# Two-layer hybrid transformer trunk: gated feed-forward blocks around three attention types

A Trainium2 kernel in Tile, and a series of changes to it. Each change is traced through the code, then its result is given.

The kernel runs two layers of ffn, mix and ffn over 512 tokens, with the 1024 features held as eight chunks of 128 partitions. TensorE computes each projection as three passes over hi and lo splits, into PSUM banks of the tags "m", "s", "t" and "o"; VectorE, ScalarE and GpSimd do the norms, softmax and splits. In mix, a front generator emits one head's scores and softmax, a back generator emits the transposes and weighted values of the front before it, and a queue of items emits projections and other side work. The function period interleaves the three by an order string and then drains front, back and queue. Tracked reads and writes on each tile, the slot counts of each tag, and matmuls kept in program order constrain the execution order.

## The inputs

The reference program's inputs, by name, type and shape:

~~~text
x: float32 [1, 512, 1024]
positions: int32 [1, 512]
ffn1_norm: float32 [2, 1024]
ffn1_wg: float32 [2, 1024, 2816]
ffn1_wu: float32 [2, 1024, 2816]
ffn1_wd: float32 [2, 2816, 1024]
mix_norm: float32 [2, 1024]
w_in: float32 [2, 1024, 2290]
mla_q_norm: float32 [2, 192]
mla_kv_norm: float32 [2, 128]
mla_w_uq: float32 [2, 192, 576]
mla_w_ukv: float32 [2, 128, 768]
nsa_pe_k: float32 [2, 32, 64]
nsa_pe_v: float32 [2, 32, 64]
nsa_phi_k1: float32 [2, 2048, 64]
nsa_phi_k2: float32 [2, 64, 64]
nsa_phi_v1: float32 [2, 2048, 64]
nsa_phi_v2: float32 [2, 64, 64]
diff_lq1: float32 [2, 32]
diff_lk1: float32 [2, 32]
diff_lq2: float32 [2, 32]
diff_lk2: float32 [2, 32]
diff_sub_norm: float32 [2, 64]
w_out: float32 [2, 1024, 1024]
ffn2_norm: float32 [2, 1024]
ffn2_wg: float32 [2, 1024, 2816]
ffn2_wu: float32 [2, 1024, 2816]
ffn2_wd: float32 [2, 2816, 1024]
final_norm: float32 [1024]
~~~

## The kernel

This version passes the check below.

~~~python
import math
from itertools import islice
from contextlib import ExitStack
import concourse.bass as bass
import concourse.tile as tile
from concourse import mybir
from concourse._compat import with_exitstack
F32 = mybir.dt.float32
F32R = mybir.dt.float32r
BF16 = mybir.dt.bfloat16
I32 = mybir.dt.int32
AF = mybir.ActivationFunctionType
ALU = mybir.AluOpType
AX = mybir.AxisListType
P = 128
T = 512
NT = T // P
D = 1024
KD = D // P
DFF = 2816
KF = DFF // P
L = 2
EPS = 1e-6
NB = 17
WPAD = 2 * (T + 32)
A_SCALE = 96.0 ** -0.5
B_SCALE = 64.0 ** -0.5
C_SCALE = 32.0 ** -0.5
INV_A = [float.fromhex(v) for v in (
    "0x1.0000000000000p+0", "0x1.c2ef780000000p-2", "0x1.8d27600000000p-3", "0x1.5dc95a0000000p-4",
    "0x1.3411900000000p-5", "0x1.0f53860000000p-6", "0x1.ddee9e0000000p-8", "0x1.a4ee400000000p-9",
    "0x1.72ba420000000p-10", "0x1.46831a0000000p-11", "0x1.1f91f00000000p-12", "0x1.fa8b860000000p-14",
    "0x1.be21880000000p-15", "0x1.88ec200000000p-16", "0x1.5a0f4e0000000p-17", "0x1.30c94e0000000p-18")]
INV_B = [float.fromhex(v) for v in (
    "0x1.0000000000000p+0", "0x1.8d27600000000p-3", "0x1.3411900000000p-5", "0x1.ddee9e0000000p-8",
    "0x1.72ba420000000p-10", "0x1.1f91f00000000p-12", "0x1.be21880000000p-15", "0x1.5a0f4e0000000p-17")]
INV_C = [float.fromhex(v) for v in (
    "0x1.0000000000000p+0", "0x1.3411900000000p-5", "0x1.72ba420000000p-10", "0x1.be21880000000p-15")]
T_POS = [(0, 0), (1, 0), (2, 0), (1, 384)]
C_ID, C_ONE, C_BLK, C_MSK, C_CM, C_C01, C_FRQ, C_SGN, C_END = 0, 128, 256, 384, 512, 640, 768, 771, 774
@with_exitstack
def tile_hybrid_trunk(ctx: ExitStack, tc: tile.TileContext, I, out, dbg=None):
    nc = tc.nc
    pe, ve, sc, gp, sy = nc.tensor, nc.vector, nc.scalar, nc.gpsimd, nc.sync
    cp = ctx.enter_context(tc.tile_pool(name="cp", bufs=1))
    wp = ctx.enter_context(tc.tile_pool(name="wp", bufs=1))
    bp = ctx.enter_context(tc.tile_pool(name="bp", bufs=1))
    tp = ctx.enter_context(tc.tile_pool(name="tp", bufs=1))
    sp = ctx.enter_context(tc.tile_pool(name="sp", bufs=1))
    pp = ctx.enter_context(tc.tile_pool(name="pp", bufs=1, space=bass.MemoryType.PSUM))
    dp = ctx.enter_context(tc.tile_pool(name="dp", bufs=1, space=bass.MemoryType.DRAM))
    uid = [0]
    def nm(s):
        uid[0] += 1
        return f"{s}_{uid[0]}"
    BANKS = {"m": 3, "s": 2, "t": 2, "o": 1}
    ALL = "mstmstmo"
    turn = [0]
    def psum(tags, shape=(P, T)):
        turn[0] += 1
        tag = tags[turn[0] % len(tags)]
        return pp.tile(list(shape), F32, tag=tag, name=nm("ps" + tag), bufs=BANKS[tag])
    def btile(dt=F32R, shape=(P, 2, T)):
        return bp.tile(list(shape), dt, tag="b", name=nm("b"), bufs=NB)
    PAIRS = {"qk": 8, "pt": 4}
    def pair(tag, dt=F32R):
        return bp.tile([P, 2, T], dt, tag=tag, name=nm(tag), bufs=PAIRS[tag])
    def tmp(dt=F32, shape=(P, T)):
        return tp.tile(list(shape), dt, tag="t", name=nm("t"), bufs=6)
    def wide():
        return tp.tile([P, 1280], F32, tag="pn", name=nm("pn"), bufs=4)
    def two():
        w = wide()
        return w[:, 0:T], w[:, T:2 * T]
    def loaded(src):
        t = tp.tile([P, T], F32, tag="xin", name=nm("xin"), bufs=2)
        sy.dma_start(t, src)
        return t
    def small(shape, tag, dt=F32, bufs=2):
        return sp.tile(list(shape), dt, tag=tag, name=nm(tag), bufs=bufs)
    def f32(ap):
        return ap.bitcast(F32) if ap.dtype == F32R else ap
    def split(src, hi, lo, scale=None, eng=ve):
        if scale is None:
            sc.copy(hi, src)
            return eng.tensor_tensor(lo, src, f32(hi), op=ALU.subtract)
        sc.mul(hi, src, scale)
        return eng.scalar_tensor_tensor(lo, src, scale, f32(hi), op0=ALU.mult, op1=ALU.subtract)
    def weight_tiles():
        return (wp.tile([P, 8 * P], F32, tag="raw", name=nm("raw"), bufs=2),
                wp.tile([P, 2, WPAD], F32R, tag="whl", name=nm("whl"), bufs=3))
    def weights(src, rows=P, cols=8 * P, eng=gp):
        raw, hl = weight_tiles()
        sy.dma_start(raw[:rows, :cols], src)
        split(raw[:rows, :cols], hl[:rows, 0, :cols], hl[:rows, 1, :cols], eng=eng)
        return hl
    def move(dst, src):
        return sy.dma_start(f32(dst), f32(src))
    PASS = ((0, 0), (0, 1), (1, 0))
    def mm3(ps, pairs, first=True, last=True):
        n = len(pairs)
        for k, (w, x) in enumerate(pairs):
            for j, (a, b) in enumerate(PASS):
                pe.matmul(ps, w(a), x(b), start=first and k == 0 and j == 0, stop=last and k == n - 1 and j == 2)
    def rsqrt(ps, mul, r):
        n = ps.shape[1]
        ms, y = tmp()[:, :n], tmp()[:, :n]
        sc.activation(y, ps, AF.Ln, bias=epst, scale=mul)
        ve.tensor_scalar(ms, ps, mul, EPS, op0=ALU.mult, op1=ALU.add)
        sc.activation(y, y, AF.Exp, scale=-0.5)
        ve.scalar_tensor_tensor(r, y, -0.5, y, op0=ALU.mult, op1=ALU.mult)
        ve.tensor_tensor(r, r, ms, op=ALU.mult)
        ve.scalar_tensor_tensor(r, r, 1.5, y, op0=ALU.add, op1=ALU.mult)
        return r
    sc.preload_act_table_set("natural_log_exp_and_others")
    gains = cp.tile([P, 3 * L + 1, KD], F32, name="gains")
    sy.dma_start(gains, I["gains"])
    x0 = [t[:, j] for t in [btile(F32) for _ in range(KD // 2)] for j in range(2)]
    w0 = [weight_tiles() for _ in range(2)]
    H = 4 * P
    for p in range(2):
        for m in range(4 * p, 4 * p + 4):
            sy.dma_start(x0[m], I["xT"][:, m])
            if m % 4 == 0:
                for j in range(2):
                    sy.dma_start(w0[j][0][:, p * H:(p + 1) * H], I["ffn1_gu"][0, 0, j, :, p * H:(p + 1) * H])
    zero = cp.tile([P, T], BF16, name="zero")
    gp.memset(zero, 0.0)
    pz = psum("m")
    for _ in range(10):
        pe.matmul(pz, zero[:, :P], zero, start=True, stop=True)
    cst = cp.tile([P, C_END], F32, name="cst")
    sy.dma_start(cst, I["consts"])
    ident = cst[:, C_ID:C_ID + P]
    ones = cst[:, C_ONE:C_ONE + P]
    blk = cst[:, C_BLK:C_BLK + P]
    cmask = cst[:, C_CM:C_CM + P].rearrange("p (i c) -> p i c", i=NT)
    c01 = cst[:, C_C01:C_C01 + P].rearrange("p (i c) -> p i c", i=NT)
    idb = cp.tile([P, P], BF16, name="idb")
    mskb = cp.tile([P, 2 * P], BF16, name="mskb")
    gp.tensor_copy(idb, ident)
    for j in range(2):
        gp.tensor_copy(mskb[:, j * P:(j + 1) * P], cst[:, C_MSK:C_MSK + P])
    epst = cp.tile([P, 1], F32, name="epst")
    gp.memset(epst, EPS)
    xs = [I["xT"]]
    POOLED = (1, 3, 6)
    class Normed:
        def __init__(self, gi, final=False):
            self.gi, self.final, self.hl, self.acc = gi, final, [], None
            if xs[-1] is not I["xT"] or gi:
                xs.append(dp.tile([P, KD, T], F32, name=nm("xs")))
            self.keep = xs[-1]
        def take(self, m, x, eng=sc):
            if self.keep is not I["xT"] and not self.final:
                sy.dma_start(self.keep[:, m], x)
            if not self.final:
                t = btile()
                split(x, t[:, 0], t[:, 1], gains[:, self.gi, m:m + 1])
                self.hl.append(t)
            sq = tmp()
            if eng is sc:
                sc.activation(sq, x, AF.Square)
                if self.final and m in POOLED:
                    gp.tensor_scalar(x, x, gains[:, self.gi, m:m + 1], None, op0=ALU.mult)
            else:
                eng.tensor_tensor(sq, x, x, op=ALU.mult)
            if self.acc is not None:
                gp.tensor_tensor(sq, sq, self.acc, op=ALU.add)
            self.acc = sq
        def place(self, m):
            if not self.final:
                return tmp()
            if m % 2 == 0:
                self.pair = btile(F32)
            self.hl.append(self.pair[:, m % 2])
            return self.hl[-1]
        def begin(self, part):
            self.sum = psum(ALL)[:, part]
            pe.matmul(self.sum, ones, self.acc[:, part], start=True, stop=False)
        def end(self, x, part):
            n = part.stop - part.start
            sq = tmp()[:, part]
            sc.activation(sq, x[:, part], AF.Square)
            pe.matmul(self.sum, ones, sq, start=False, stop=True)
            rs = rsqrt(self.sum, 1.0 / D, small([P, T], "rstd")[:, part])
            for m in range(0, KD, 2):
                o = wide()[:, :2 * n].rearrange("p (m t) -> p m t", m=2)
                for j in range(2):
                    if m + j in POOLED:
                        gp.tensor_tensor(o[:, j], self.hl[m + j][:, part], rs, op=ALU.mult)
                    else:
                        ve.scalar_tensor_tensor(o[:, j], self.hl[m + j][:, part], gains[:, self.gi, m + j:m + j + 1], rs, op0=ALU.mult, op1=ALU.mult)
                sy.dma_start(out[:, m:m + 2, part], o)
        def total(self, product, tags="o"):
            self.sum = psum(tags)
            product(self.sum, ones, self.acc, start=True, stop=True)
    tabs = dp.tile([3, 2, P, T], F32, name="tabs")
    def rotary():
        pos_i = tmp(I32)
        sy.dma_start(pos_i, I["positions"].broadcast_to([P, T]))
        pos = tmp()
        ve.tensor_copy(pos, pos_i)
        c1 = 6.28125
        c2 = float.fromhex("0x1.fb4p-10")
        c3 = 2 * math.pi - c1 - c2
        for g in range(3):
            n, r = two()
            ve.tensor_scalar(r, pos, cst[:, C_FRQ + g:C_FRQ + g + 1], None, op0=ALU.mult)
            ve.tensor_scalar(n, r, 1.0 / (2 * math.pi), 12582912.0, op0=ALU.mult, op1=ALU.add)
            ve.tensor_scalar(n, n, -12582912.0, None, op0=ALU.add)
            for c in (c1, c2, c3):
                ve.scalar_tensor_tensor(r, n, -c, r, op0=ALU.mult, op1=ALU.add)
            ve.tensor_scalar(r, r, 3.1415925, -3.1415925, op0=ALU.min, op1=ALU.max)
            s, h = two()
            sc.activation(s, r, AF.Sin)
            sc.activation(h, r, AF.Sin, scale=0.5)
            ve.tensor_scalar(s, s, cst[:, C_SGN + g:C_SGN + g + 1], None, op0=ALU.mult)
            ve.tensor_tensor(h, h, h, op=ALU.mult)
            ve.tensor_scalar(h, h, -2.0, 1.0, op0=ALU.mult, op1=ALU.add)
            sy.dma_start(tabs[g, 0], h)
            sy.dma_start(tabs[g, 1], s)
    last_silu = [None]
    def ffn(l, xn, wgu, wd, nxt, hook=None, begin=None):
        rs = None
        hs = []
        for f in range(KF):
            if f == 4 and hook:
                hook()
            pss = []
            for j in range(2):
                if f == 0 and begin:
                    pss = begin(xn, psum(ALL), psum(ALL))
                    break
                w = weights(wgu[l, f, j], eng=ve)
                pj = psum(ALL)
                mm3(pj, [((lambda a, k=k: w[:, a, k * P:(k + 1) * P]), (lambda b, k=k: xn.hl[k][:, b])) for k in range(KD)])
                pss.append(pj)
            if rs is None:
                xn.total(pe.matmul, ALL)
                rs = rsqrt(xn.sum, 1.0 / D, small([P, T], "rstd"))
            g, u = two()
            ve.tensor_tensor(g, pss[0], rs, op=ALU.mult)
            last_silu[0] = sc.activation(g, g, AF.Silu)
            ve.tensor_tensor(u, pss[1], rs, op=ALU.mult)
            gp.tensor_tensor(u, u, g, op=ALU.mult)
            ht = pair("qk") if f < 8 else pair("pt") if f < 12 else btile()
            split(u, ht[:, 0], ht[:, 1])
            hs.append(ht)
        if nxt.final:
            with tc.issue_after(last_silu[0].ins):
                sc.preload_act_table_set("natural_log_exp_and_others")
        for m in range(KD):
            x = loaded(xn.keep[:, m])
            xo = nxt.place(m)
            ends = nxt.final and m == KD - 1
            ws = []
            for part in (slice(0, T // 2), slice(T // 2, T)) if ends else (slice(0, T),):
                py = psum(ALL)[:, part]
                for c0 in range(0, KF, 8):
                    n = min(8, KF - c0)
                    if c0 // 8 == len(ws):
                        ws.append(weights(wd[l, m, :, c0 * P:(c0 + n) * P], cols=n * P, eng=ve))
                    w = ws[c0 // 8]
                    mm3(py, [((lambda a, k=k: w[:, a, k * P:(k + 1) * P]),
                              (lambda b, k=k: hs[c0 + k][:, b, part])) for k in range(n)],
                        first=c0 == 0, last=c0 + n == KF)
                if ends:
                    nxt.begin(part)
                ve.scalar_tensor_tensor(xo[:, part], py, 0.5, x[:, part], op0=ALU.mult, op1=ALU.add)
                if ends:
                    nxt.end(xo, part)
            if not ends:
                nxt.take(m, xo)
    def begin(xn, *pss):
        for k in range(KD):
            xn.take(k, x0[k], gp)
            for j in range(2):
                raw, hl = w0[j]
                if k % 4 == 0:
                    c = slice(k * P, k * P + H)
                    split(raw[:, c], hl[:, 0, c], hl[:, 1, c])
                mm3(pss[j], [((lambda a: hl[:, a, k * P:(k + 1) * P]), (lambda b: xn.hl[k][:, b]))], k == 0, k == KD - 1)
        return pss
    SWAP16 = [(i + 16) % 32 for i in range(32)]
    SWAP8 = [i + 8 if i < 8 else i - 8 if i < 16 else i for i in range(32)]
    SWAP4 = [i + 4 if i < 4 else i - 4 if i < 8 else i for i in range(32)]
    def rope(src, cos, sin, swap, r0=0, r1=P, eng=gp):
        t, sw = tmp()[r0:r1], tmp()[r0:r1]
        ve.stream_shuffle(sw, src, swap)
        ve.tensor_tensor(t, src, cos[r0:r1], op=ALU.mult)
        eng.tensor_tensor(sw, sw, sin[r0:r1], op=ALU.mult)
        eng.tensor_tensor(t, t, sw, op=ALU.add)
        return t
    def tables(g, by):
        t = btile(F32)
        for j in range(2):
            gp.tensor_tensor(t[:, j], loaded(tabs[g, j]), by, op=ALU.mult)
        return t[:, 0], t[:, 1]
    def mm(*args, **kw):
        return tc.keep_in_program_order(pe.matmul(*args, **kw))
    def mm3y(ps, pairs):
        n = len(pairs)
        for k, (w, x) in enumerate(pairs):
            for j, (a, b) in enumerate(PASS):
                mm(ps, w(a), x(b), start=k == j == 0, stop=k == n - 1 and j == 2)
                yield
    def turn_tile(dst, src, idn):
        return tc.keep_in_program_order(pe.transpose(dst, src, idn))
    def scores(passes, out):
        w = wide()
        pn = [w[:, 0:128], w[:, 128:384], w[:, 384:768], w[:, 768:1280]]
        sm = small([P, NT], "sm", bufs=4)
        for tiles in ((1, 0), (2,), (3,)):
            bank = psum("s")
            m = P * len(tiles)
            part, c = {}, 0
            for i in tiles:
                n = (i + 1) * P
                part[i] = bank[:, c:c + n]
                for j, (q, k) in enumerate(passes):
                    mm(part[i], q[:, i * P:n], k[:, :n], start=i == tiles[0] and j == 0, stop=False, skip_group_check=True)
                c += n
            d = tiles[0] * P
            mm(bank[:, d:d + m], idb, mskb[:, :m], start=False, stop=True, skip_group_check=True)
            for i in tiles:
                nmx = small([P, 1], "nmx", bufs=8)
                ve.reduce_max(nmx, part[i], axis=AX.X, negate=True)
                sc.activation(pn[i], part[i], AF.Exp, bias=nmx, accum_out=sm[:, i:i + 1])
            if tiles[0] == NT - 1:
                out += [pn, sm]
            yield
    def turned(pn, pt):
        for b in range(3):
            bank = psum("t")
            for j in range(NT):
                bb, c = T_POS[j]
                if bb != b:
                    continue
                for i in range(j, NT):
                    o = c + (i - j) * P
                    turn_tile(bank[:, o:o + P], pn[i][:, j * P:(j + 1) * P], ident)
            n = 2 * P if b == 2 else T
            t = pair("pt") if b < 2 else tp.tile([P, 2, 2 * P], F32R, tag="pt2", name=nm("pt2"), bufs=2)
            split(bank[:, :n], t[:, 0, :n], t[:, 1, :n])
            pt.append(t)
            yield
    def weigh(po, pt, v, first, last):
        for j in range(NT):
            b, c = T_POS[j]
            ph, pl = (pt[b][:, k, c:c + T - j * P] for k in range(2))
            mm(po[:, j * P:], v[:, j], ph, start=first and j == 0, stop=False, skip_group_check=True)
            mm(po[:64, j * P:], v[:, j, 0:64], pl, start=False, stop=last and j == NT - 1, skip_group_check=True)
            if j == 0:
                yield
        yield
    def fold(po, dst):
        sc.copy(dst, po[64:128])
        ve.tensor_tensor(dst, po[0:64], dst, op=ALU.add)
    def scale_rows(pn, f):
        for i in range(NT):
            if i < 2:
                sc.mul(pn[i], pn[i], f[:, i:i + 1])
            else:
                ve.tensor_scalar(pn[i], pn[i], f[:, i:i + 1], None, op0=ALU.mult)
    def period(front, back, items, order):
        n = sum(k for k, _ in items)
        queue = [g for _, g in items]
        done, dots = 0, 0
        def work(upto):
            nonlocal done
            while queue and done < upto:
                if next(queue[0], queue) is queue:
                    queue.pop(0)
                else:
                    done += 1
        total = order.count(".")
        for c in order:
            if c == ".":
                dots += 1
                work(n * dots / total)
            elif c == "f" and front:
                next(front, None)
            elif c == "b" and back:
                next(back, None)
        for g in (front, back):
            for _ in g or ():
                pass
        while queue:
            for _ in queue.pop(0):
                pass
    def mix(l, xn, nxt):
        xg = xn.hl
        with tc.issue_after(last_silu[0].ins):
            table_set = sc.preload_act_table_set("natural_log_exp_and_others")
        rs = []
        S = {}
        ot = [None] * 8
        def norm():
            xn.total(mm)
            with tc.issue_after(table_set.ins):
                rs.append(rsqrt(xn.sum, 1.0 / D, small([P, T], "rstd")))
        def norm_token():
            ps = psum("t")
            for i in range(NT):
                turn_tile(ps[:, i * 32:(i + 1) * 32], rs[0][:32, i * P:(i + 1) * P], ident[:32, :32])
            rn = small([P, NT], "rn")
            ve.tensor_copy(rn, ps[:, :P].rearrange("p (i c) -> p i c", i=NT)[:, :, 0])
            rs.append(rn)
        def project(c, done, eng=gp):
            w = weights(I["w_in"][l, c], eng=eng)
            pj = psum("m")
            yield from mm3y(pj, [((lambda a, k=k: w[:, a, k * P:(k + 1) * P]), (lambda b, k=k: xg[k][:, b])) for k in range(KD)])
            done(pj)
        def project2(c0, c1):
            cs = []
            for c in (c0, c1):
                w = weights(I["w_in"][l, c], eng=ve)
                cs.append((c, w, psum("m")))
            for part in (range(KD - 1), range(KD - 1, KD)):
                for c, w, pj in cs:
                    for k in part:
                        for j, (a, b) in enumerate(PASS):
                            f = pe.matmul if c == c0 and k == j == 0 else mm
                            f(pj, w[:, a, k * P:(k + 1) * P], xg[k][:, b], start=k == j == 0, stop=k == KD - 1 and j == 2)
                    if c == c0 and part[0] == 0:
                        norm()
            for c, w, pj in cs:
                c_done(c, ve)(pj)
        def scaled(pj, by):
            t = tmp()
            ve.tensor_tensor(t, pj, by, op=ALU.mult)
            return t
        def halves(t, scale=None):
            hl = btile()
            n = t.shape[0]
            split(t, hl[:n, 0], hl[:n, 1], scale)
            return hl
        def park(t):
            d = dp.tile([P] + list(t.shape[1:]), F32, name=nm("park"))
            sy.dma_start(d, f32(t))
            return d
        def values(w2, key, eng=gp):
            w = [weights(w2[l, p], eng=eng) for p in range(2)]
            v = S[key] = [btile(shape=(P, NT, 2, P)) for _ in range(2)]
            for i in range(NT):
                if i % 2 == 0:
                    pj = psum("m")
                o = 2 * P * (i % 2)
                yield from mm3y(pj[:, o:o + 2 * P], [((lambda a, k=k: xg[k][:, a, i * P:(i + 1) * P]),
                                                      (lambda b, k=k: w[k // 4][:, b, k % 4 * 2 * P:(k % 4 + 1) * 2 * P])) for k in range(KD)])
                if i % 2:
                    for j in (i - 1, i):
                        for c in range(2):
                            src = pj[:, (j % 2 * 2 + c) * P:(j % 2 * 2 + c + 1) * P].rearrange("p (h d) -> p h d", h=2)
                            split(src, v[c][:, j, :, 0:64], v[c][:, j, :, 64:128], rs[1][:, j:j + 1])
        def gathered(po, n, s):
            if s == 0:
                S["of"] = tmp()
            fold(po, S["of"][64 * s:64 * s + 64])
            if s == 1:
                ot[n] = halves(S["of"])
        def c_init():
            S["tab"] = tables(2, rs[0])
            dl = small([P, 4, 32], "dl", bufs=1)
            sy.dma_start(dl, I["diff_l"][l:l + 1].broadcast_to([P, 4, 32]))
            dn = S["dn"] = small([P, 1], "dn")
            sy.dma_start(dn, I["sub_norm"][l])
            lam0 = 0.8 - 0.6 * math.exp(-0.3 * l)
            ve.tensor_tensor(dl[:, 0:2], dl[:, 0:2], dl[:, 2:4], op=ALU.mult)
            le = small([P, 2], "le")
            ve.reduce_sum(le, dl[:, 0:2], axis=AX.X)
            sc.activation(le, le, AF.Exp)
            nlam = S["nlam"] = small([P, 1], "nlam")
            ve.tensor_tensor(nlam, le[:, 1:2], le[:, 0:1], op=ALU.subtract)
            ve.tensor_scalar(nlam, nlam, -lam0, None, op0=ALU.add)
            ve.tensor_scalar(dn, dn, 1.0 - lam0, None, op0=ALU.mult)
        def c_done(c, eng=gp):
            def done(pj):
                if "tab" not in S:
                    c_init()
                S[c] = park(halves(rope(pj, *S["tab"], SWAP4, eng=eng), C_SCALE if c < 14 else None))
            return done
        def c_load(h):
            a, s = h // 2, h % 2
            qk = S["cqk", h] = [pair("qk"), pair("qk")]
            for c in range(2):
                src = S[12 + 2 * c + a][64 * s:64 * s + 64].rearrange("(m r) j n -> j r m n", m=2)
                for j in range(3):
                    move(qk[c][32 * j:32 * j + 32], src[PASS[j][1 - c]])
        def c_front(h):
            qk = S["cqk", h]
            pns = []
            for m in range(2):
                o = []
                yield from scores([(qk[0][:96, m], qk[1][:96, m])], o)
                ve.reciprocal(o[1], o[1])
                pns.append(o)
            (p1, s1), (p2, s2) = pns
            ve.tensor_scalar(s2, s2, S["nlam"], None, op0=ALU.mult)
            for j in range(NT):
                sc.mul(p2[j], p2[j], s2[:, j:j + 1])
                ve.scalar_tensor_tensor(p1[j], p1[j], s1[:, j:j + 1], p2[j], op0=ALU.mult, op1=ALU.add)
            S["c", h] = p1
        def c_back(h):
            a, s = h // 2, h % 2
            pt = []
            yield from turned(S["c", h], pt)
            po = psum("o")
            yield from weigh(po, pt, S["cv"][a][:, :, s], True, True)
            if s == 0:
                S["of"] = tmp()
            fold(po, S["of"][64 * s:64 * s + 64])
            if s == 1:
                q = S["csq"] = tmp()
                S["cof"] = S["of"]
                sc.activation(q, S["of"], AF.Square)
        def c_norm(a):
            pj = psum("t")
            mm(pj, blk, S["csq"], start=True, stop=True)
            of = S["cof"]
            ve.tensor_tensor(of, of, rsqrt(pj, 1.0 / 64, tmp()), op=ALU.mult)
            ot[a] = park(halves(of, S["dn"]))
            yield
        def a_query0(pj):
            mg = S["mg"]
            t = scaled(pj, rs[0])
            q = S["aq0"] = tmp()
            sc.activation(q, t, AF.Square)
            S["ca0"] = halves(t, mg[:, 0:1])
        def a_query1(pj):
            mg = S["mg"]
            t = S["at1"] = scaled(pj, rs[0])
            q = S["aq1"] = tmp()
            sc.activation(q[:64], t[:64], AF.Square)
            ca1 = S["ca1"] = halves(t[:64], mg[:64, 1:2])
            kp = rope(t[64:96], loaded(tabs[0, 0]), loaded(tabs[0, 1]), SWAP16, 64, 96)
            split(kp, ca1[64:96, 0], ca1[64:96, 1])
        def a_norm():
            pq = psum("t")
            mm(pq, ones, S["aq0"], start=True, stop=False)
            mm(pq, ones[:64], S["aq1"][:64], start=False, stop=True)
            rq = rsqrt(pq, 1.0 / 192, tmp())
            ta = S["ta"] = btile(F32)
            ve.tensor_scalar(ta[0:64, 0], rq[0:64], A_SCALE, None, op0=ALU.mult)
            for j in range(2):
                ve.scalar_tensor_tensor(ta[64:96, j], loaded(tabs[0, j])[64:96], A_SCALE, rq[64:96], op0=ALU.mult, op1=ALU.mult)
            yield
            gps = psum("t")
            for i in range(NT):
                turn_tile(gps[:, i * 32:(i + 1) * 32], S["at1"][96:128, i * P:(i + 1) * P], ident[96:128, 96:128])
            gate = S["gate"] = small([P, NT, 32], "gate", bufs=1)
            gf = gate.rearrange("p i c -> p (i c)")
            sc.activation(gf, gps[:, :P], AF.Exp, scale=-1.0)
            ve.tensor_scalar(gf, gf, 1.0, None, op0=ALU.add)
            ve.reciprocal(gf, gf)
            yield
        def a_latent0(pj):
            mg = S["mg"] = small([P, 3], "mg")
            sy.dma_start(mg, I["mla_g"][l])
            t = S["at2"] = scaled(pj, rs[0])
            q = S["aq2"] = tmp()
            sc.activation(q, t, AF.Square)
        def a_latent1():
            t = S["at2"]
            pk = psum("t")
            mm(pk, ones, S["aq2"], start=True, stop=True)
            rk = rsqrt(pk, 1.0 / P, tmp())
            ve.scalar_tensor_tensor(t, t, S["mg"][:, 2:3], rk, op0=ALU.mult, op1=ALU.mult)
            S["ca2"] = halves(t)
            yield
        def a_values(a):
            ca2 = S["ca2"]
            w = S["wa", a] = weights(I["w_a"][l, a], cols=640)
            pj = psum("m")
            for i in range(NT):
                yield from mm3y(pj[:, i * P:(i + 1) * P], [((lambda b: ca2[:, b, i * P:(i + 1) * P]), (lambda c: w[:, c, 384:512]))])
            v = S["av", a] = bp.tile([P, NT, 2, P], F32R, tag="qk", name=nm("qk"), bufs=PAIRS["qk"])
            p4 = pj.rearrange("p (i h d) -> p i h d", i=NT, h=2)
            split(p4, v[:, :, :, 0:64], v[:, :, :, 64:128])
        def a_keys(a):
            ca1, ca2, w = S["ca1"], S["ca2"], S["wa", a]
            pk = psum("m")
            yield from mm3y(pk, [((lambda c: w[:, c, 512:640]), (lambda b: ca2[:, b]))])
            for j in range(2):
                k = S["ak", 2 * a + j] = pair("qk")
                split(pk[64 * j:64 * j + 64], k[0:64, 0], k[0:64, 1])
                move(k[64:96], ca1[64:96])
        def a_query(h):
            a, s = h // 2, h % 2
            w, ca0, ca1, ta = S["wa", a], S["ca0"], S["ca1"], S["ta"]
            q = S["aq", h] = pair("qk")
            pj = psum("m")
            yield from mm3y(pj[:96], [((lambda c: w[:, c, 96 * s:96 * s + 96]), (lambda b: ca0[:, b])),
                                      ((lambda c: w[:64, c, 192 + 96 * s:192 + 96 * s + 96]), (lambda b: ca1[:64, b]))])
            t, sw = tmp(), tmp()
            ve.tensor_tensor(t[:96], pj[:96], ta[:96, 0], op=ALU.mult)
            ve.stream_shuffle(sw[64:96], pj[64:96], SWAP16)
            gp.tensor_tensor(sw[64:96], sw[64:96], ta[64:96, 1], op=ALU.mult)
            gp.tensor_tensor(t[64:96], t[64:96], sw[64:96], op=ALU.add)
            split(t[:96], q[:96, 0], q[:96, 1])
        def a_front(h):
            q, k = S["aq", h], S["ak", h]
            o = []
            yield from scores([(q[:96, b], k[:96, c]) for c, b in PASS], o)
            pn, sm = S["a", h] = o
            ve.reciprocal(sm, sm)
            scale_rows(pn, sm)
        def a_back(h):
            a, s = h // 2, h % 2
            pt = []
            yield from turned(S["a", h][0], pt)
            po = psum("o")
            yield from weigh(po, pt, S["av", a][:, :, s], True, True)
            gathered(po, 2 + a, s)
            if s == 1 and a < 2:
                ot[2 + a] = park(ot[2 + a])
        def b_rope(c):
            def done(pj):
                if "tabb" not in S:
                    S["tabb"] = tables(1, rs[0])
                S["b", c] = park(halves(rope(pj, *S["tabb"], SWAP8), B_SCALE if c < 6 else None))
            return project(c, done)
        def b_token():
            def done(pj):
                S["b", 9] = park(halves(scaled(pj, rs[0])))
            return project(9, done)
        def compress(n):
            d, phi, pe_t = (S["b", 8], I["phi_k1"], I["pe_k"]) if n == "k" else (S["b", 9], I["phi_v1"], I["pe_v"])
            pt = small([64, 32], "pe", bufs=1)
            sy.dma_start(pt, pe_t[l])
            ph = small([64, 2, 32], "peh", F32R, bufs=1)
            split(pt, ph[:, 0], ph[:, 1])
            xt = wp.tile([P, 2, WPAD], F32R, tag="whl", name=nm("whl"), bufs=3)
            k = xt.rearrange("p j (g n) -> p j g n", g=2)
            src = d.rearrange("(g d) j n -> d j g n", g=2)
            pb = ph.unsqueeze(2).broadcast_to([64, 2, 2, 32])
            for j in range(2):
                move(k[0:64, j, :, 0:T], src[:, j])
                move(k[64:128, j, :, 0:T - 8], src[:, j, :, 8:])
                move(k[0:64, j, :, T:], pb[:, j])
                move(k[64:128, j, :, T:T + 24], pb[:, j, :, 8:])
            xk = xt.rearrange("p j (g n b) -> p j g n b", g=2, b=16)
            w = weights(phi[l])
            pj = psum("m")
            p3 = pj[:, :68].rearrange("p (g n) -> p g n", g=2)
            yield from mm3y(p3, [((lambda a, b=b: w[:, a, b * P:(b + 1) * P]), (lambda a, b=b: xk[:, a, :, :, b])) for b in range(8)])
            y1 = small([64, 2, 34], "y1", bufs=1)
            sc.copy(y1, p3[64:128])
            bias = small([64, 1], "cb")
            ve.tensor_tensor(bias, p3[0:64, 0, 32:33], y1[:, 0, 33:34], op=ALU.add)
            z = small([64, 2, 32], "cz", bufs=1)
            gp.memset(z, 0.0)
            ve.scalar_tensor_tensor(z[:, :, 0:31], p3[0:64, :, 0:31], bias, y1[:, :, 1:32], op0=ALU.add, op1=ALU.add)
            e = small([64, 2, 32], "ce", bufs=1)
            sc.activation(e, z, AF.Exp, scale=-1.0)
            ve.tensor_scalar(e, e, 1.0, None, op0=ALU.add)
            ve.reciprocal(e, e)
            ve.tensor_tensor(z, z, e, op=ALU.mult)
            zh = S["z", n] = small([64, 2, 64], "czh", F32R)
            split(z.rearrange("p g c -> p (g c)"), zh[:, 0], zh[:, 1])
        def b_queries(i):
            q = pair("qk")
            src = S["b", 3 + i].rearrange("(s d) j n -> j d s n", s=2)
            for j in range(2):
                move(q[64 * j:64 * j + 64], src[j])
            S["q", 2 * i], S["q", 2 * i + 1] = q[:, 0], q[:, 1]
        def compressed0():
            zk, zv = S["z", "k"], S["z", "v"]
            p2h = weights(I["phi2"][l], 64, 192)
            pj = psum("m")
            yield from mm3y(pj[:, :64], [((lambda a: p2h[:64, a, 0:128]), (lambda b: zk[:, b]))])
            kc = S["kc"] = small([P, 2, 2, 32], "kc", F32R, bufs=1)
            split(pj[:, :64].rearrange("p (g c) -> p g c", g=2), kc[:, :, 0], kc[:, :, 1])
            pj = psum("m")
            for g in range(2):
                yield from mm3y(pj[:32, 64 * g:64 * g + 64], [((lambda a: zv[:, a, 32 * g:32 * g + 32]), (lambda b: p2h[:64, b, 128:192]))])
            vc = small([32, 2, P], "vc", F32R, bufs=1)
            split(pj[:32, :P].rearrange("p (g d) -> p g d", g=2), vc[:, :, 0:64], vc[:, :, 64:128])
            vca = S["vca"] = small([P, 6, P], "vca", F32R, bufs=1)
            gp.memset(f32(vca), 0.0)
            for h in range(6):
                r = 32 * (h % 4)
                move(vca[r:r + 32, h], vc[:, h // 3])
        def compressed1():
            kc = S["kc"]
            S["ct"] = []
            for i0 in (0, 2):
                t = tmp()
                S["ct"].append(t)
                t4 = t[:, :384].rearrange("p (i h c) -> p i h c", i=2, h=6)
                for i in range(2):
                    p4 = psum("m")[:, :384].rearrange("p (h b c) -> p h b c", h=6, b=2)
                    for h in range(6):
                        mm(p4[:, h], S["q", h][:, (i0 + i) * P:(i0 + i + 1) * P], kc[:, h // 3], start=True, stop=True)
                        yield
                    ve.tensor_tensor(t4[:, i], p4[:, :, 0], cmask[:, i0 + i].unsqueeze(1).broadcast_to([P, 6, 32]), op=ALU.add)
                    ve.tensor_tensor(t4[:, i], p4[:, :, 1], t4[:, i], op=ALU.add)
                mx = small([P, 2, 6], "cmx")
                ve.reduce_max(mx, t4, axis=AX.X)
                ve.tensor_tensor(t4, t4, mx.unsqueeze(3).broadcast_to([P, 2, 6, 32]), op=ALU.subtract)
                sc.activation(t[:, :384], t[:, :384], AF.Exp)
                ve.reduce_sum(mx, t4, axis=AX.X)
                ve.reciprocal(mx, mx)
                gc = S["gate"][:, i0:i0 + 2, 0:18].rearrange("p i (h b) -> p i h b", b=3)[:, :, :, 0]
                ve.tensor_tensor(mx, mx, gc, op=ALU.mult)
                gp.tensor_tensor(t4, t4, c01[:, i0:i0 + 2].unsqueeze(2).broadcast_to([P, 2, 6, 32]), op=ALU.mult)
                gp.tensor_tensor(t4, t4, mx.unsqueeze(3).broadcast_to([P, 2, 6, 32]), op=ALU.mult)
        def compressed2():
            pca = S["pca"] = [btile(), btile()]
            cb = [psum("t"), psum("t")]
            for i in range(NT):
                t, o, r = S["ct"][i // 2], i * P, i % 2 * 192
                turn_tile(cb[0][:, o:o + P], t[:, r:r + P], ident)
                turn_tile(cb[1][:64, o:o + P], t[:, r + P:r + 192], ident)
            split(cb[0], pca[0][:, 0], pca[0][:, 1])
            split(cb[1][:64], pca[1][:64, 0], pca[1][:64, 1])
            yield
        def b_keys(c, g):
            k = S["k", c, g] = btile()
            for d in range(2):
                S["last"] = move(k[64 * d:64 * d + 64], S["b", 6 + c][64 * g:64 * g + 64])
        def b_front(h, c):
            k = S["k", c, h // 3]
            o = []
            yield from scores([(S["q", h], k[:, j]) for j in range(2)], o)
            pn, sm = S["b", h, c] = o
            ve.reciprocal(sm, sm)
            ve.tensor_tensor(sm, sm, S["gate"][:, :, 3 * h + 1 + c], op=ALU.mult)
            scale_rows(pn, sm)
        def b_back(h, c):
            g, s = h // 3, h % 2
            pt = []
            yield from turned(S["b", h, c][0], pt)
            if c == 0:
                S["po"] = psum("o")
            po = S["po"]
            yield from weigh(po, pt, S["bv"][c][:, :, g], c == 0, False)
            if c == 1:
                n = P if h < 4 else 64
                pa, va = S["pca"][h // 4], S["vca"]
                mm(po, va[:n, h], pa[:n, 0], start=False, stop=False, skip_group_check=True)
                mm(po[:64], va[:n, h, 0:64], pa[:n, 1], start=False, stop=True, skip_group_check=True)
                gathered(po, 5 + h // 2, s)
        def out_init():
            S["x"] = []
            with tc.issue_after(S["last"].ins):
                for i in range(4):
                    t = btile()
                    move(t, ot[i])
                    ot[i] = t
                for m in range(0, KD, 2):
                    t = btile(F32)
                    sy.dma_start(t, xn.keep[:, m:m + 2])
                    S["x"] += [t[:, 0], t[:, 1]]
        def out_part(m, c0, tags="m"):
            x = S["x"]
            w = weights(I["w_out"][l, m, :, c0 * P:(c0 + 4) * P], cols=4 * P, eng=ve if c0 else gp)
            py = psum(tags)
            yield from mm3y(py, [((lambda a, k=k: w[:, a, k * P:(k + 1) * P]), (lambda b, k=k: ot[c0 + k][:, b])) for k in range(4)])
            ve.tensor_tensor(x[m], py, x[m], op=ALU.add)
            if c0:
                nxt.take(m, x[m])
        def do(f, *args):
            f(*args)
            return
            yield
        CP, AP, BP = "ff...f.bf.f.b.bf..bb...", "f.bf..b.bf..b..b.", "f.bf..b.fb..b.b."
        P1 = lambda c, done: (24, project(c, done))
        BR = lambda c: (24, b_rope(c))
        AV, AK, AQ = (lambda a: (12, a_values(a))), (lambda a: (3, a_keys(a))), (lambda h: (6, a_query(h)))
        project2(12, 14)
        c_load(0)
        V = values(I["w_vc"], "cv", ve)
        for c in (13, 15):
            for _ in project(c, c_done(c, ve), ve):
                pass
        norm_token()
        for _ in V:
            pass
        period(c_front(0), None, [P1(2, a_latent0), P1(0, a_query0)], CP)
        c_load(1), c_load(2)
        period(c_front(1), c_back(0), [(1, a_latent1()), P1(1, a_query1), BR(8)], CP)
        c_load(3)
        period(c_front(2), c_back(1), [(2, a_norm()), (24, b_token()), AV(0), AK(0)], CP)
        period(c_front(3), c_back(2), [AQ(0), (1, c_norm(0)), BR(3), AQ(1)], CP)
        period(a_front(0), c_back(3), [BR(4), BR(5)], AP)
        period(a_front(1), a_back(0), [AV(1), AK(1), AQ(2), (1, c_norm(1)), AQ(3), (24, compress("k"))], AP)
        period(a_front(2), a_back(1), [BR(6), BR(7)], AP)
        V = values(I["w_vb"], "bv")
        period(a_front(3), a_back(2), [AV(2), AK(2), AQ(4), AQ(5), (24, compress("v"))], AP)
        for i in range(3):
            b_queries(i)
        b_keys(0, 0)
        period(a_front(4), a_back(3), [(48, islice(V, 48)), (9, compressed0())], AP)
        b_keys(1, 0)
        period(a_front(5), a_back(4), [(16, islice(V, 16)), (24, compressed1()), (32, V)], AP)
        out_init()
        n = [(h, c) for h in range(6) for c in range(2)]
        part = (st for m in range(KD) for st in out_part(m, 0))
        O = lambda k: (k, islice(part, k))
        period(b_front(0, 0), a_back(5), [O(8), (1, compressed2())], BP)
        for j in range(12):
            if j == 4:
                b_keys(0, 1), b_keys(1, 1)
            period(b_front(*n[j + 1]) if j < 11 else None, b_back(*n[j]), [O(8)], BP)
        for _ in part:
            pass
        for m in range(KD):
            for _ in out_part(m, 4, ALL):
                pass
    nx = Normed(0)
    for l in range(L):
        xn, nx = nx, Normed(3 * l + 1)
        ffn(l, xn, I["ffn1_gu"], I["ffn1_d"], nx, *((rotary, begin) if l == 0 else ()))
        if dbg == "ffn1":
            break
        xn, nx = nx, Normed(3 * l + 2)
        mix(l, xn, nx)
        if dbg == "mix":
            break
        xn, nx = nx, Normed(3 * l + 3, l == L - 1)
        ffn(l, xn, I["ffn2_gu"], I["ffn2_d"], nx)
    if dbg:
        for m in range(KD):
            sy.dma_start(out[:, m], loaded(nx.keep[:, m]))
        return
def _consts():
    import numpy as np
    c = np.zeros((P, C_END), np.float32)
    i = np.arange(P)
    c[:, C_ID:C_ID + P] = np.eye(P)
    c[:, C_ONE:C_ONE + P] = 1.0
    c[:, C_BLK:C_BLK + P] = (i[:, None] // 64 == i[None, :] // 64)
    c[:, C_MSK:C_MSK + P] = np.where(i[None, :] > i[:, None], -1e30, 0.0)
    for t in range(NT):
        q = t * P + i[:, None]
        j = np.arange(32)[None, :]
        ok = (16 * j + 31 <= q) & (j < 31)
        c[:, C_CM + 32 * t:C_CM + 32 * t + 32] = np.where(ok, 0.0, -1e30)
        c[:, C_C01 + 32 * t:C_C01 + 32 * t + 32] = ok
    for g, (inv, per) in enumerate(((INV_A, 32), (INV_B, 64), (INV_C, 32))):
        n = len(inv)
        for p in range(P):
            r = p % per
            if r < 2 * n:
                c[p, C_FRQ + g] = inv[r % n]
                c[p, C_SGN + g] = -1.0 if r < n else 1.0
    return c
def _lay(inputs):
    import numpy as np
    v = {k: np.asarray(a) for k, a in inputs.items()}
    o = {"consts": _consts()}
    o["xT"] = v["x"][0].T.reshape(KD, P, T).transpose(1, 0, 2)
    o["positions"] = v["positions"]
    g = [v[n][l] for l in range(L) for n in ("ffn1_norm", "mix_norm", "ffn2_norm")] + [v["final_norm"]]
    o["gains"] = np.stack(g).reshape(3 * L + 1, KD, P).transpose(2, 0, 1)
    for f in ("ffn1", "ffn2"):
        w = np.stack([v[f + "_wg"], v[f + "_wu"]], 1)
        o[f + "_gu"] = w.reshape(L, 2, KD, P, KF, P).transpose(0, 4, 1, 3, 2, 5).reshape(L, KF, 2, P, KD * P)
        o[f + "_d"] = v[f + "_wd"].reshape(L, KF, P, KD, P).transpose(0, 3, 2, 1, 4).reshape(L, KD, P, KF * P)
    B, C = 352, 352 + 1170
    cols = list(range(0, 128)) + list(range(128, 192)) + list(range(320, 352))
    gates = list(range(B + 1152, B + 1170))
    wi = v["w_in"]
    pad = np.zeros((L, D, 14), np.float32)
    bq = list(range(B, B + 384))
    kv = B + 384
    part = {n: list(range(kv + 128 * j, kv + 128 * j + 128)) for j, n in enumerate(("kc", "vc", "ks", "vs", "kw", "vw"))}
    rest = list(range(192, 320)) + bq + part["ks"] + part["kw"] + part["kc"] + part["vc"] + part["vs"] + part["vw"] + list(range(C, C + 768))
    w = np.concatenate([wi[:, :, cols], wi[:, :, gates], pad, wi[:, :, rest]], 2)
    wk = w.reshape(L, 2, KD // 2, P, 18, P)
    o["w_in"] = w.reshape(L, KD, P, 18, P).transpose(0, 3, 2, 1, 4).reshape(L, 18, P, KD * P)[:, :16]
    for n, c in (("w_vb", 10), ("w_vc", 16)):
        o[n] = wk[:, :, :, :, c:c + 2].transpose(0, 1, 3, 2, 4, 5).reshape(L, 2, P, KD * P)
    zero = np.zeros((L, 64), np.float32)
    o["mla_g"] = np.stack([v["mla_q_norm"][:, :P], np.concatenate([v["mla_q_norm"][:, P:], zero], 1), v["mla_kv_norm"]], 2)
    uq = np.concatenate([v["mla_w_uq"], np.zeros((L, 64, 576), np.float32)], 1).reshape(L, 2, P, 3, 192)
    kvw = v["mla_w_ukv"].reshape(L, P, 3, 2, 2, 64)
    o["w_a"] = np.concatenate([uq[:, 0], uq[:, 1], kvw[:, :, :, :, 1].reshape(L, P, 3, P), kvw[:, :, :, :, 0].reshape(L, P, 3, P)],
                              3).transpose(0, 2, 1, 3)
    for n in "kv":
        ph = v[f"nsa_phi_{n}1"].reshape(L, 2, 2, 8, 64, 64)
        o[f"phi_{n}1"] = ph.transpose(0, 2, 4, 3, 1, 5).reshape(L, P, 8 * P)
        o[f"pe_{n}"] = v[f"nsa_pe_{n}"].transpose(0, 2, 1)
    o["phi2"] = np.concatenate([v["nsa_phi_k2"], v["nsa_phi_k2"], v["nsa_phi_v2"]], 2)
    o["diff_l"] = np.stack([v["diff_lq1"], v["diff_lq2"], v["diff_lk1"], v["diff_lk2"]], 1)
    o["sub_norm"] = np.concatenate([v["diff_sub_norm"], v["diff_sub_norm"]], 1)[:, :, None]
    rows = list(range(768, 1024)) + list(range(768))
    wo = v["w_out"][:, rows]
    o["w_out"] = wo.reshape(L, KD, P, KD, P).transpose(0, 3, 2, 1, 4).reshape(L, KD, P, KD * P)
    return {k: np.ascontiguousarray(a) for k, a in o.items()}
def kernel(**inputs):
    import numpy as _np
    import concourse.bacc as _bacc
    import concourse.tile as _tile
    from concourse import mybir as _mybir
    from concourse.bass_utils import run_bass_kernel_spmd as _run
    nc = _bacc.Bacc("TRN2", target_bir_lowering=False, num_devices=1)
    arrays, args = {}, {}
    for name, a in _lay(inputs).items():
        arrays[f"in_{name}_dram"] = a
        args[name] = nc.dram_tensor(f"in_{name}_dram", a.shape, _mybir.dt.from_np(a.dtype), kind="ExternalInput").ap()
    out = nc.dram_tensor("out_0_dram", (P, KD, T), F32, kind="ExternalOutput").ap()
    with _tile.TileContext(nc, schedule_with_timeline_sim=True) as tc:
        tile_hybrid_trunk(tc, args, out)
    r = _run(nc, [arrays], core_ids=[0])
    got = r.results[0]["out_0_dram"]
    return _np.ascontiguousarray(got.transpose(1, 0, 2).reshape(D, T).T[None])
~~~

## The check

Each version is built for the chip and then run in the instruction-level simulator with its race detector on. The run must end, and the outputs must be finite and agree with the reference within bounds. A version can fail by a data race (a PSUM bank conflict among them), a semaphore race, a deadlock, NaN or inf, wrong values, a read of memory that it has not written, or a refusal by the build. The simulator fills memory that was never written with NaN and refuses most reads of bytes that still belong to an earlier tile. Tile gives a tile its slot at its first write; tiles of one tag take their slots in the order in which the code first writes them, while other ready work may be reordered; a deadlock over slots is found when the kernel is built.

## Change 1, to the kernel above

~~~diff
--- before.py
+++ after.py
@@ -765,7 +765,10 @@
             f(*args)
             return
             yield
-        CP, AP, BP = "ff...f.bf.f.b.bf..bb...", "f.bf..b.bf..b..b.", "f.bf..b.fb..b.b."
+        CP, AP, BP = "f.f..f.f.bf.bf.bf.bf.b...", "ff.b.f.b.f.b.b.b..", "ff.b.f.b.f.b.b.b."
+        P1 = lambda c, done: (24, project(c, done))
+        BR = lambda c: (24, b_rope(c))
+        CP, AP, BP = "f.f..f.f.bf.bf.bf.bf.b...", "ff.b.f.b.f.b.b.b..", "ff.b.f.b.f.b.b.b."
         P1 = lambda c, done: (24, project(c, done))
         BR = lambda c: (24, b_rope(c))
         AV, AK, AQ = (lambda a: (12, a_values(a))), (lambda a: (3, a_keys(a))), (lambda h: (6, a_query(h)))
~~~

The change replaces the order strings CP, AP and BP, which interleave front, back and queued-item steps in period, and writes those strings and the P1 and BR lambdas twice. Two things are to be checked: whether the long-lived tmp tiles of tag "t" never need more than six slots at once in the new emission order, and whether each front and back generator finds its S entries already made.

Few tmp() tiles outlive their step. The first period leaves S["at2"], S["aq2"] and S["aq0"]. In the second, a_latent1's matmul consumes S["aq2"] before rsqrt writes y, ms and r, so five are held; afterwards only S["aq0"] stays. a_query1 adds S["at1"], S["aq1"] and two rope tiles, again five. The items sum to 49 steps, used up at the twelfth dot, so c_back(0) drains first and writes S["of"]. The tail of b_rope(8) then takes sw and t, making exactly six. a_norm consumes the three query tiles, and later periods hold at most five.

period drains front, back and queue before it returns, whatever the string. Each c_load(h) precedes c_front(h), and S["c", h] is complete one period before c_back(h). AQ(h), AK(h // 2) and AV(h // 2) finish in earlier periods than a_front(h) and a_back(h). b_keys at j == 4 precedes b_front(3, 0), and compressed2 precedes b_back(0, 1). The second printing rebinds equal values.

Verdict: it passes the check.

Result: the version passed the check.

## Change 2, to the kernel above

~~~diff
--- before.py
+++ after.py
@@ -38,6 +38,31 @@
     "0x1.0000000000000p+0", "0x1.3411900000000p-5", "0x1.72ba420000000p-10", "0x1.be21880000000p-15")]
 T_POS = [(0, 0), (1, 0), (2, 0), (1, 384)]
 C_ID, C_ONE, C_BLK, C_MSK, C_CM, C_C01, C_FRQ, C_SGN, C_END = 0, 128, 256, 384, 512, 640, 768, 771, 774
+PLAN = [
+    ("c0", "", "ff...f.bf.f.b.bf..bb...", "p2 p0 cl1 cl2"),
+    ("c1", "c0", "ff...f.bf.f.b.bf..bb...", "lat p1 b8 cl3"),
+    ("c2", "c1", "ff...f.bf.f.b.bf..bb...", "an t9 av0 ak0"),
+    ("c3", "c2", "ff...f.bf.f.b.bf..bb...", "aq0 cn0 b3 aq1"),
+    ("a0", "c3", "f.bf..b.bf..b..b.", "b4 b5"),
+    ("a1", "a0", "f.bf..b.bf..b..b.", "av1 ak1 aq2 cn1 aq3 phk"),
+    ("a2", "a1", "f.bf..b.bf..b..b.", "b6 b7"),
+    ("a3", "a2", "f.bf..b.bf..b..b.", "av2 ak2 aq4 aq5 phv bq0 bq1 bq2 bk00"),
+    ("a4", "a3", "f.bf..b.bf..b..b.", "v48 kv bk10"),
+    ("a5", "a4", "f.bf..b.bf..b..b.", "v16 pc v32 out"),
+    ("b00", "a5", "f.bf..b.fb..b.b.", "o8 pt"),
+    ("b01", "b00", "f.bf..b.fb..b.b.", "o8"),
+    ("b10", "b01", "f.bf..b.fb..b.b.", "o8"),
+    ("b11", "b10", "f.bf..b.fb..b.b.", "o8"),
+    ("b20", "b11", "f.bf..b.fb..b.b.", "o8"),
+    ("b21", "b20", "f.bf..b.fb..b.b.", "bk01 bk11 o8"),
+    ("b30", "b21", "f.bf..b.fb..b.b.", "o8"),
+    ("b31", "b30", "f.bf..b.fb..b.b.", "o8"),
+    ("b40", "b31", "f.bf..b.fb..b.b.", "o8"),
+    ("b41", "b40", "f.bf..b.fb..b.b.", "o8"),
+    ("b50", "b41", "f.bf..b.fb..b.b.", "o8"),
+    ("b51", "b50", "f.bf..b.fb..b.b.", "o8"),
+    ("", "b51", "f.bf..b.fb..b.b.", "o8"),
+]
 @with_exitstack
 def tile_hybrid_trunk(ctx: ExitStack, tc: tile.TileContext, I, out, dbg=None):
     nc = tc.nc
@@ -102,6 +127,16 @@
         for k, (w, x) in enumerate(pairs):
             for j, (a, b) in enumerate(PASS):
                 pe.matmul(ps, w(a), x(b), start=first and k == 0 and j == 0, stop=last and k == n - 1 and j == 2)
+    def rsqrt_slow(ps, mul, r):
+        ms, y = tmp(), tmp()
+        sc.activation(y, ps, AF.Ln, bias=epst, scale=mul)
+        sc.activation(ms, ps, AF.Identity, bias=epst, scale=mul)
+        sc.activation(y, y, AF.Exp, scale=-0.5)
+        gp.tensor_tensor(r, y, y, op=ALU.mult)
+        gp.tensor_tensor(r, r, ms, op=ALU.mult)
+        sc.activation(r, r, AF.Identity, bias=halft, scale=-0.5)
+        gp.tensor_tensor(r, r, y, op=ALU.mult)
+        return r
     def rsqrt(ps, mul, r):
         n = ps.shape[1]
         ms, y = tmp()[:, :n], tmp()[:, :n]
@@ -143,6 +178,8 @@
         gp.tensor_copy(mskb[:, j * P:(j + 1) * P], cst[:, C_MSK:C_MSK + P])
     epst = cp.tile([P, 1], F32, name="epst")
     gp.memset(epst, EPS)
+    halft = cp.tile([P, 1], F32, name="halft")
+    gp.memset(halft, 1.5)
     xs = [I["xT"]]
     POOLED = (1, 3, 6)
     class Normed:
@@ -765,46 +802,34 @@
             f(*args)
             return
             yield
-        CP, AP, BP = "ff...f.bf.f.b.bf..bb...", "f.bf..b.bf..b..b.", "f.bf..b.fb..b.b."
-        P1 = lambda c, done: (24, project(c, done))
-        BR = lambda c: (24, b_rope(c))
-        AV, AK, AQ = (lambda a: (12, a_values(a))), (lambda a: (3, a_keys(a))), (lambda h: (6, a_query(h)))
         project2(12, 14)
         c_load(0)
-        V = values(I["w_vc"], "cv", ve)
         for c in (13, 15):
             for _ in project(c, c_done(c, ve), ve):
                 pass
         norm_token()
-        for _ in V:
+        for _ in values(I["w_vc"], "cv", ve):
             pass
-        period(c_front(0), None, [P1(2, a_latent0), P1(0, a_query0)], CP)
-        c_load(1), c_load(2)
-        period(c_front(1), c_back(0), [(1, a_latent1()), P1(1, a_query1), BR(8)], CP)
-        c_load(3)
-        period(c_front(2), c_back(1), [(2, a_norm()), (24, b_token()), AV(0), AK(0)], CP)
-        period(c_front(3), c_back(2), [AQ(0), (1, c_norm(0)), BR(3), AQ(1)], CP)
-        period(a_front(0), c_back(3), [BR(4), BR(5)], AP)
-        period(a_front(1), a_back(0), [AV(1), AK(1), AQ(2), (1, c_norm(1)), AQ(3), (24, compress("k"))], AP)
-        period(a_front(2), a_back(1), [BR(6), BR(7)], AP)
         V = values(I["w_vb"], "bv")
-        period(a_front(3), a_back(2), [AV(2), AK(2), AQ(4), AQ(5), (24, compress("v"))], AP)
-        for i in range(3):
-            b_queries(i)
-        b_keys(0, 0)
-        period(a_front(4), a_back(3), [(48, islice(V, 48)), (9, compressed0())], AP)
-        b_keys(1, 0)
-        period(a_front(5), a_back(4), [(16, islice(V, 16)), (24, compressed1()), (32, V)], AP)
-        out_init()
-        n = [(h, c) for h in range(6) for c in range(2)]
-        part = (st for m in range(KD) for st in out_part(m, 0))
-        O = lambda k: (k, islice(part, k))
-        period(b_front(0, 0), a_back(5), [O(8), (1, compressed2())], BP)
-        for j in range(12):
-            if j == 4:
-                b_keys(0, 1), b_keys(1, 1)
-            period(b_front(*n[j + 1]) if j < 11 else None, b_back(*n[j]), [O(8)], BP)
-        for _ in part:
+        O = (st for m in range(KD) for st in out_part(m, 0))
+        ITEMS = {
+            "p": lambda c: (24, project(c, (a_query0, a_query1, a_latent0)[c])), "b": lambda c: (24, b_rope(c)), "t": lambda c: (24, b_token()),
+            "lat": lambda: (4, a_latent1()), "an": lambda: (8, a_norm()), "av": lambda a: (6, a_values(a)), "ak": lambda a: (3, a_keys(a)),
+            "aq": lambda h: (6, a_query(h)), "cn": lambda a: (4, c_norm(a)), "v": lambda n: (n / 2, islice(V, n)),
+            "phk": lambda: (12, compress("k")), "phv": lambda: (12, compress("v")), "kv": lambda: (5, compressed0()),
+            "pc": lambda: (12, compressed1()), "pt": lambda: (2, compressed2()), "o": lambda n: (n, islice(O, n)),
+            "cl": lambda h: (0, do(c_load, h)), "bq": lambda i: (0, do(b_queries, i)), "bk": lambda c, g: (0, do(b_keys, c, g)),
+            "out": lambda: (0, do(out_init)),
+        }
+        for front, back, order, items in PLAN:
+            run = lambda f, t: f and {"c": c_front, "a": a_front, "b": b_front, "C": c_back, "A": a_back, "B": b_back}[t](*map(int, f[1:]))
+            todo = []
+            for it in items.split():
+                name = it.rstrip("0123456789")
+                arg = it[len(name):]
+                todo.append(ITEMS[name](*(map(int, arg) if name == "bk" else [int(arg)] if arg else [])))
+            period(front and run(front, front[0]), back and run(back, back[0].upper()), todo, order)
+        for _ in O:
             pass
         for m in range(KD):
             for _ in out_part(m, 4, ALL):
~~~

The change drives the mixer's periods from a PLAN table and an ITEMS dictionary with new weights, makes loads queue items, and adds the uncalled rsqrt_slow and its halft constant. Two things are to be checked: whether the islice pieces of V run values through its last split into S["bv"], and whether the "qk" slots suffice when c_load and b_queries run inside period.

mm3y yields once per matmul, so each i in values costs 8 × 3 = 24 yields and the four cost 96. The four split calls for j = 2 and j = 3 stand after the 96th yield and run only if V is resumed once more. The pieces are islice(V, 48), islice(V, 16) and islice(V, 32), 96 in all, and an islice that has delivered its count stops without resuming V. period drains the islice, and no other line touches V.

So [:, 2:4] of both S["bv"] tiles is never written. In b_back(0, 0), weigh reads v[:, j] at j = 2, and those bytes still belong to the "b" tile that held the slot before.

The "qk" slots are not at fault. c_load(3) brings the C heads to eight tiles, the slot count. The b_queries run in a drain after a_front(3). Beside av1, av2 and four A operands, only the third waits, for a_front(4), which needs none of them.

Verdict: it reads memory that it has not written, or goes out of bounds.

Result: the version read memory that it had not written, or went out of bounds.

~~~text
RuntimeError: Attempt to read data for sbuf tensor b_701_4301 (id: 541) accessed memory that's potentially conflicting with
  - b_396_2986 (line 89, id: 329)
~~~

## Change 3, on top of change 1

~~~diff
--- before.py
+++ after.py
@@ -137,10 +137,9 @@
     cmask = cst[:, C_CM:C_CM + P].rearrange("p (i c) -> p i c", i=NT)
     c01 = cst[:, C_C01:C_C01 + P].rearrange("p (i c) -> p i c", i=NT)
     idb = cp.tile([P, P], BF16, name="idb")
-    mskb = cp.tile([P, 2 * P], BF16, name="mskb")
+    mskb = cp.tile([P, P], BF16, name="mskb")
     gp.tensor_copy(idb, ident)
-    for j in range(2):
-        gp.tensor_copy(mskb[:, j * P:(j + 1) * P], cst[:, C_MSK:C_MSK + P])
+    gp.tensor_copy(mskb, cst[:, C_MSK:C_MSK + P])
     epst = cp.tile([P, 1], F32, name="epst")
     gp.memset(epst, EPS)
     xs = [I["xT"]]
@@ -311,23 +310,16 @@
         w = wide()
         pn = [w[:, 0:128], w[:, 128:384], w[:, 384:768], w[:, 768:1280]]
         sm = small([P, NT], "sm", bufs=4)
-        for tiles in ((1, 0), (2,), (3,)):
-            bank = psum("s")
-            m = P * len(tiles)
-            part, c = {}, 0
-            for i in tiles:
-                n = (i + 1) * P
-                part[i] = bank[:, c:c + n]
-                for j, (q, k) in enumerate(passes):
-                    mm(part[i], q[:, i * P:n], k[:, :n], start=i == tiles[0] and j == 0, stop=False, skip_group_check=True)
-                c += n
-            d = tiles[0] * P
-            mm(bank[:, d:d + m], idb, mskb[:, :m], start=False, stop=True, skip_group_check=True)
-            for i in tiles:
-                nmx = small([P, 1], "nmx", bufs=8)
-                ve.reduce_max(nmx, part[i], axis=AX.X, negate=True)
-                sc.activation(pn[i], part[i], AF.Exp, bias=nmx, accum_out=sm[:, i:i + 1])
-            if tiles[0] == NT - 1:
+        for i in range(NT):
+            n = (i + 1) * P
+            ps = psum("s")
+            for j, (q, k) in enumerate(passes):
+                mm(ps[:, :n], q[:, i * P:n], k[:, :n], start=j == 0, stop=False)
+            mm(ps[:, n - P:n], idb, mskb, start=False, stop=True)
+            nmx = small([P, 1], "nmx", bufs=8)
+            ve.reduce_max(nmx, ps[:, :n], axis=AX.X, negate=True)
+            sc.activation(pn[i], ps[:, :n], AF.Exp, bias=nmx, accum_out=sm[:, i:i + 1])
+            if i == NT - 1:
                 out += [pn, sm]
             yield
     def turned(pn, pt):
~~~

The change makes scores handle each of the four query tiles in its own "s" bank with its own yield, narrows mskb to one block, and drops skip_group_check there. Two things are to be checked: whether the mask matmul on ps[:, n - P:n] validly closes the group opened over ps[:, :n], and whether the two "s" banks are released in time for four yields per call.

For each i the pass j == 0 opens ps[:, :n] with start=True, and the other passes cover the same n columns. The mask matmul covers the last 128 of them with start=False. The PSUM page of the Trainium skill says that such a matmul adds where the written bit is set, and that the last flag has no effect. The first pass set all n bits, so idb adds mskb onto the diagonal block, queries i*P to n against keys n - P to n. Every start=False matmul stays inside columns that its own bank opened, so the group is plain without the skipped check.

Each turn emits its matmuls, reduce_max and Exp before its yield. The third turn takes the first turn's bank, whose two readers are already emitted and need only nmx, with eight slots, and their own pn[i] and sm columns. None waits for a later bank. c_front now yields eight times, matching eight f in CP; a_front and b_front yield four, and code after the last yield runs in period's drain.

Verdict: it passes the check.

Result: the version passed the check.

## Change 4, on top of change 3

~~~diff
--- before.py
+++ after.py
@@ -805,9 +805,11 @@
             for _ in out_part(m, 4, ALL):
                 pass
     nx = Normed(0)
+    for m in range(KD):
+        nx.take(m, loaded(I["xT"][:, m]))
     for l in range(L):
         xn, nx = nx, Normed(3 * l + 1)
-        ffn(l, xn, I["ffn1_gu"], I["ffn1_d"], nx, *((rotary, begin) if l == 0 else ()))
+        ffn(l, xn, I["ffn1_gu"], I["ffn1_d"], nx, rotary if l == 0 else None)
         if dbg == "ffn1":
             break
         xn, nx = nx, Normed(3 * l + 2)
@@ -820,6 +822,12 @@
         for m in range(KD):
             sy.dma_start(out[:, m], loaded(nx.keep[:, m]))
         return
+    nx.total(pe.matmul)
+    rs = rsqrt(nx.sum, 1.0 / D, small([P, T], "rstd"))
+    for m in range(KD):
+        o = tmp()
+        (gp if m % 3 == 2 else ve).tensor_tensor(o, nx.hl[m], rs, op=ALU.mult)
+        sy.dma_start(out[:, m], o)
 def _consts():
     import numpy as np
     c = np.zeros((P, C_END), np.float32)
~~~

The change feeds the first Normed from loaded chunks before the layer loop, calls the first ffn without begin, and appends a final normalisation that writes out. Two things are to be checked: whether nx.acc holds the squares of all KD chunks when the appended nx.total reads it, and whether the values last written to out carry the final gains exactly once.

In the last ffn, "ends = nxt.final and m == KD - 1" sends chunk 7 through nxt.begin and nxt.end, and "if not ends:" skips nxt.take. After __init__ sets self.acc to None, only take assigns it, so nx.acc holds the squares of chunks 0 to 6. end added chunk 7's square by a matmul into its own sum; the appended nx.total takes a new bank and multiplies ones by self.acc alone. The new rs therefore divides the squares of 896 features by D = 1024 and comes out too large.

take scales in place only the chunks in POOLED, 1, 3 and 6. For the rest, end applied gains while writing its o tiles and left self.hl alone. The appended loop multiplies nx.hl[m] by rs only, so chunks 0, 2, 4, 5 and 7 carry no gain. Its stores to out[:, m] are traced after end's stores to the same bytes, and the write-after-write dependency makes them stand. The early loop is not the cause: it gives Normed(0) all eight chunks. The output is wrong in scale.

Verdict: it gives wrong values.

Result: the version gave wrong values.

~~~text
output 0 (1, 512, 1024): relative error 6.788e-01 (under 2e-2 is asked for); farthest at (0, 404, 906): 4.658823490142822 for 32.907020568847656
~~~
